# A change to a kernel

A Trainium2 kernel in raw Bass. Each change is traced through the code before it is run; then its result is given, and at the end why.

## The inputs

From the reference program:

~~~python
D_MODEL = 1024
BATCH = 1
SEQ = 256
DEPTH = 2
HEAD_DIM = 64
N_HEADS_SB = 8
N_HEADS_RET = 8
N_HEADS_SWA = 16
N_KV_SWA = 4
WINDOW = 128
Q_BLOCK = 128
RET_CHUNK = 128
ROPE_THETA = 10000.0
N_GROUPS = 4
EXPERTS_PER_GROUP = 8
N_EXPERTS = N_GROUPS * EXPERTS_PER_GROUP
TOP_K_IN_GROUP = 2
D_EXPERT = 512
MOE_BLOCK = 256
EPS = 1e-6
W_SB = N_HEADS_SB * HEAD_DIM
W_RET = N_HEADS_RET * HEAD_DIM
IN_AB = 3 * W_SB + 4 * W_RET
OUT_AB = W_SB + W_RET
W_Q_SWA = N_HEADS_SWA * HEAD_DIM
W_KV_SWA = N_KV_SWA * HEAD_DIM
IN_C = W_Q_SWA + 2 * W_KV_SWA
N_EVEN = (DEPTH + 1) // 2
N_ODD = DEPTH // 2
kernel_name = 'hybrid_sb_retnet_swa_hmoe'
_drawn_inputs = setup_inputs
def setup_inputs(seed: int = 0) -> dict:
    key = jax.random.key(seed)
    ks = jax.random.split(key, 20)
    f32 = jnp.float32
    nrm = lambda k, shape, fan_in: jax.random.normal(k, shape, f32) * (fan_in ** -0.5)
    return {
        'x': jax.random.normal(ks[0], (BATCH, SEQ, D_MODEL), f32),
        'attn_norm_g': 1.0 + 0.02 * jax.random.normal(ks[1], (DEPTH, D_MODEL), f32),
        'ffn_norm_g': 1.0 + 0.02 * jax.random.normal(ks[2], (DEPTH, D_MODEL), f32),
        'w_in_ab': nrm(ks[3], (N_EVEN, D_MODEL, IN_AB), D_MODEL),
        'w_out_ab': nrm(ks[4], (N_EVEN, OUT_AB, D_MODEL), OUT_AB),
        'ret_gn_g': 1.0 + 0.02 * jax.random.normal(ks[5], (N_EVEN, W_RET), f32),
        'w_in_c': nrm(ks[6], (N_ODD, D_MODEL, IN_C), D_MODEL),
        'b_in_c': 0.02 * jax.random.normal(ks[7], (N_ODD, IN_C), f32),
        'sinks': 0.5 * jax.random.normal(ks[8], (N_ODD, N_HEADS_SWA), f32),
        'w_out_c': nrm(ks[9], (N_ODD, W_Q_SWA, D_MODEL), W_Q_SWA),
        'b_out_c': 0.02 * jax.random.normal(ks[10], (N_ODD, D_MODEL), f32),
        'w_group': nrm(ks[11], (DEPTH, D_MODEL, N_GROUPS), D_MODEL),
        'w_expert_router': nrm(ks[12], (DEPTH, D_MODEL, N_EXPERTS), D_MODEL),
        'w_gate': nrm(ks[13], (DEPTH, N_EXPERTS, D_MODEL, D_EXPERT), D_MODEL),
        'w_up': nrm(ks[14], (DEPTH, N_EXPERTS, D_MODEL, D_EXPERT), D_MODEL),
        'w_down': nrm(ks[15], (DEPTH, N_EXPERTS, D_EXPERT, D_MODEL), D_EXPERT),
        'final_norm_g': 1.0 + 0.02 * jax.random.normal(ks[16], (D_MODEL,), f32),
    }
def setup_inputs(seed=0):
    import zlib
    import numpy as np
    out = dict(_drawn_inputs(seed))
    spreads = {}
    factors = {'sinks': 4.896, 'final_norm_g': 2.864}
    for name, (base, spread) in spreads.items():
        noise = np.random.default_rng([zlib.crc32(name.encode()), seed]).standard_normal(out[name].shape)
        drawn = base * np.exp(spread * noise) if base else spread * noise
        out[name] = __import__('jax').numpy.asarray(drawn.astype(out[name].dtype))
    for name, factor in factors.items():
        out[name] = (out[name] * factor).astype(out[name].dtype)
    return out
~~~

## The kernel

This version passes the check below. Parts that the changes do not touch are left out, as marked.

~~~python
from contextlib import ExitStack
import numpy as np
import concourse.bass as bass
from concourse import mybir
F32 = mybir.dt.float32
I32 = mybir.dt.int32
ALU = mybir.AluOpType
ACT = mybir.ActivationFunctionType
AX_X = mybir.AxisListType.X
P = 128
D = 1024
S = 256
NB = S // P
KD = D // P
HD = 64
HALF = 512
DEPTH = 2
SB_HEADS = 8
SB_GROUPS = SB_HEADS // 2
RET_HEADS = 8
TRI = 384
AB_IN = 7
AB_UNITS = AB_IN + 2
SWA_HEADS = 16
KV_HEADS = 4
C_IN = 3
# ... lines 27 to 32 stand in the diff
PER_GROUP = EXPERTS // GROUPS
DE = 512
MH = DE // P
CAP = 32
QUAD = P // CAP
PASSES = S // CAP
QUADS = EXPERTS // QUAD
QUAD_UNITS = 3 * QUAD
ROUTER = GROUPS + EXPERTS
RING = 7
LOOP = 8
PARKED = 3
UNIT = 4096
SPARE = 4
HALF_UNIT = UNIT // 2
EARLY_LOADS = 1
EARLY_UPS = ({6: (0, 1)}, {4: (0, 2), 6: (1, 3)})
SECOND_QUAD = (1, 4)
PER_QUAD = 5
LOGIT_PITCH = 64
# ... lines 53 to 63 left out
def by_chunk(rows):
    return rows.reshape(-1, P, KD).transpose(1, 0, 2).reshape(P, -1)
def chunk_columns(w):
    return np.ascontiguousarray(w.reshape(D, P, KD).transpose(0, 2, 1).reshape(D, D))
def out_units_by_halves(w):
# ... lines 69 to 74 stand in the diff
    return np.ascontiguousarray(w.reshape(DEPTH, QUADS, QUAD, P, KD, DE).transpose(0, 1, 3, 4, 2, 5))
def column_units(w, cols):
    return np.ascontiguousarray(np.stack([w[:, c:c + HALF].reshape(P, KD, HALF) for c in cols]))
def rotary_columns(w):
    cols = np.arange(AB_IN * HALF)
    order = [[j + i for i in (0, 2, 1, 3)] for j in range(0, RET_HEADS, 4)]
    for u in (3, 4):
        unit = [u * HALF + h * HD + half * (HD // 2) + np.arange(HD // 2) for four in order for half in range(2) for h in four]
# ... lines 83 to 92 left out
    before = (p < c).astype(f32)
# ... lines 94 to 106 left out
    one, other = np.arange(PER_GROUP)[:, None], np.arange(PER_GROUP)[None, :]
    ahead_of = np.where(other < one, -LEAST, np.where(other > one, 0, BIG))
    row = np.concatenate([np.arange(1, CAP + 1), np.arange(FAR, FAR + CAP), ahead_of.reshape(-1)])
# ... lines 110 to 114 left out
def hybrid_trunk(nc, b_in_c, sinks, w_gate, w_up, w_down, xT, w_ab, w_c, wo_ab, wo_c, gain_table, early_table,
                 late_table, decay_table, rope_table, out):
    ctx = ExitStack()
    with ctx:
# ... lines 119 to 123 left out
        hT = sb("hT", [P, KD, S])
# ... lines 125 to 130 left out
        ones = sb("ones", [P, P])
# ... lines 132 to 146 left out
        def flat(v):
            return v.rearrange("p a b -> p (a b)")
# ... lines 149 to 210 left out
        pos[0] = UNIT
        pick, pick_w = carve(NB, P), carve(NB, P)
        e_h, e_hT = carve(DE), carve(MH, P)
        pick_wT = carve(S)
# ... lines 215 to 221 stand in the diff
        outT = squared
        spent = [0]
# ... lines 224 to 235 left out
        g_ahead = small(NB * GROUPS, GROUPS)
# ... lines 237 to 240 left out
        more = small(PASSES - 1)
# ... lines 242 to 248 left out
        ident, before, neg_from = spot["ident"], spot["before"], spot["neg_from"]
# ... lines 250 to 255 left out
        bank = [ctx.enter_context(nc.psum_tensor(f"bank{i}", [P, HALF], F32)) for i in range(8)]
# ... lines 257 to 266 left out
        squares = sem("squares")
        summed = sem("summed")
        dve_chunks = sem("dve_chunks")
# ... lines 270 to 293 left out
        moe = []
        for l in range(DEPTH):
# ... lines 296 to 298 left out
            m["landed"] = [sem(f"m{l}_landed{i}") for i in range(LOOP)]
            moe.append(m)
        out_v = out.rearrange("(p k) n -> p k n", k=KD)
        FIRST_CHUNKS = [slice(0, 2), slice(2, 4), slice(4, KD)]
        wo_c_v = wo_c.rearrange("(u c p) n -> u p c n", u=2, p=P)
        H_BANKS = [0, 1, 2, 3]
# ... lines 305 to 312 stand in the diff
            return t.rearrange("p (c n) -> p c n", c=4)
        def home(s):
            return ring[:, s, :] if s < RING else arena[:, spare(s - RING):spare(s - RING) + UNIT]
        def homes(s, n):
            return store[:, s * UNIT:(s + n) * UNIT]
        def slot_in(s):
# ... lines 319 to 324 stand in the diff
            if l == 0:
                return lambda c, k: slot_halves(s)[:, k // 4, c, k % 4 * P:(k % 4 + 1) * P]
            return lambda c, k: slot_out(s)[:, c, k * P:(k + 1) * P]
        LOOP_SLOTS = [[3, 4, 5, 6, RING + 3, 0, 1, 2]] * DEPTH
        PARK_SLOTS = [RING, RING + 1, RING + 2]
# ... lines 330 to 332 left out
        def ring_place(i, j):
            if i == 0:
                v, turns = (j if j < LOOP else j - PARKED), 0
            else:
                which, t = i
                v, turns = FIRST_RING + which * QUAD_UNITS + j, 3 * t
            return v % LOOP, v // LOOP + 1 + turns
        def singly(i):
            return i == 0 or isinstance(i[1], int) and i == (0, 0)
        def landing(i, j):
            if singly(i):
                return ring_place(i, j)
            if i[0] == 0 and j >= QUAD_UNITS - 2:
                return ring_place((0, 0), j)[0], i[1] + 3
            if i[0] == 0 and j in (QUAD + 2, QUAD + 3):
                return ring_place((0, 0), QUAD + 2)[0], i[1] + 2
            return ring_place(i, j - j % QUAD)
# ... lines 350 to 370 left out
        def chunk_of(banks, k):
            return bank[banks[k % 4]][:, (k // 4) * S:(k // 4 + 1) * S]
        SQUARES = [0, KD, 2 * KD, 2 * KD + KD // 2, 3 * KD + KD // 2]
        SCALED = SQUARES
# ... lines 375 to 380 stand in the diff
        def hr_bank(b, high):
            return bank[(7, 4)[b] if high else 4 + b]
        SEVENS = (2, 5, 6, C_LOW, C_HIGH)
        SEVEN_BANKS = {2: (0, 1, 3), 5: (2, 3, 1), 6: (0, 1, 2), C_LOW: (2, 3, 4), C_HIGH: (0, 1, 2)}
        PRODUCTS, TURNS, KEPT = 6, 3, 3
        LO, HI = slice(0, S), slice(S, HALF)
        def x_quarter(l, b, high):
            chunks = slice(high, KD, 2) if l else slice(4 * high, 4 * high + 4)
# ... lines 389 to 391 left out
        def w_quarter(u, high, right):
            unit = slot_in(u % RING if u < AB_UNITS else c_slot(u - AB_UNITS))
# ... lines 394 to 399 left out
        def _(sp):
# ... lines 401 to 407 left out
            def load(l, quad, j, k):
                sp.dma_start(home(LOOP_SLOTS[l][k]), units(l, quad, j)).then_inc(moe[l]["landed"][k], 16)
            def first(l, j):
                load(l, 0, j, ring_place(0, j)[0])
            def part_of_up(l, j, lo, hi, last=False):
                k = ring_place(0, j)[0]
                sp.dma_start(home(LOOP_SLOTS[l][k])[:, lo:hi], units(l, 0, j)[:, lo:hi]).then_inc(
                    moe[l]["landed"][k] if last else early_up[EARLY_UPS[l][j][0]], 16)
            def park(l, n):
                sp.dma_start(home(PARK_SLOTS[n]), units(l, 0, 2 * QUAD + n)).then_inc(parked[n], 16)
            def experts(l):
# ... lines 419 to 422 left out
                sp.dma_start(flat(hT[:]), last_rows[:, 0:HALF_UNIT]).then_inc(m["low_landed"], 16)
                sp.wait_ge(m["low_used"], 1)
                sp.dma_start(home(LOOP_SLOTS[l][0])[:, 0:HALF_UNIT], last_rows[:, HALF_UNIT:UNIT]).then_inc(m["landed"][0], 16)
                sp.wait_ge(m["low_used"], 2)
                k = ring_place((0, 0), 0)[0]
                sp.dma_start(home(LOOP_SLOTS[l][k])[:, 0:HALF_UNIT], units(l, 1, 0)[:, 0:HALF_UNIT]).then_inc(early_up[1], 16)
                sp.wait_ge(m["used"], 1)
                sp.dma_start(home(LOOP_SLOTS[l][k])[:, HALF_UNIT:UNIT], units(l, 1, 0)[:, HALF_UNIT:UNIT]).then_inc(m["landed"][k], 16)
# ... lines 431 to 437 left out
                last = sp.value_load(rounds[0:1, l, 1:2], min_val=QUADS - 1, max_val=QUADS * PASSES - 1)
                half = sp.value_load(rounds[0:1, l, 3:4], min_val=QUADS // 2 - 1, max_val=QUADS * PASSES // 2 - 1)
                def last_units(quad, k):
                    src = units_of(l, quad, QUAD_UNITS - 2, 2)
                    sp.dma_start(home(LOOP_SLOTS[l][k]), src[:, 0:UNIT]).then_inc(m["landed"][k], 16)
                    for lo, landed in ((0, m["low_landed"]), (HALF_UNIT, m["landed"][k + 1])):
                        sp.dma_start(home(LOOP_SLOTS[l][k + 1])[:, lo:lo + HALF_UNIT],
                                     src[:, UNIT + lo:UNIT + lo + HALF_UNIT]).then_inc(landed, 16)
# ... lines 446 to 494 left out
            last = experts(0)
# ... lines 496 to 543 left out
            def link(op):
                steps[0] += 1
                op.then_inc(pool_step, 1)
                pool.wait_ge(pool_step, steps[0])
# ... lines 548 to 571 left out
            def experts(l):
                m = moe[l]
                def weighted(i):
                    pool.tensor_tensor(quad_rows(pick_w), quad_rows(pick), of_quad(gate_all, i % QUADS),
                                       ALU.mult).then_inc(m["pick_w"], 1)
                pool.wait_ge(once["gates"], l + 1)
                weighted(0)
                pool.wait_ge(once["rounds"], l + 1)
                n = pool.value_load(rounds[0:1, l, 0:1], min_val=QUADS, max_val=QUADS * PASSES)
                with pool.Fori(1, n) as i:
                    pool.wait_ge(m["pick"], i + 1)
                    pool.wait_ge(m["pickT"], i)
                    weighted(i)
# ... lines 585 to 603 left out
        def _(act):
            steps = [0]
            def link(op):
                steps[0] += 1
                op.then_inc(act_step, 1)
                act.wait_ge(act_step, steps[0])
# ... lines 610 to 647 left out
            def keep(u, dst, part):
                l = u // AB_UNITS
                b, cols = ((0, LO), (0, HI), (1, HI))[part]
# ... lines 651 to 699 left out
            for j in range(2):
                act.wait_ge(ab["ret_o"], 2 * j + 2)
                act.activation(flat(r_oT[:, 2 * j:2 * j + 2, :]), bank[4 + j][:], ACT.Copy).then_inc(ab["oT"], 1)
# ... lines 703 to 709 left out
            def experts(l):
# ... lines 711 to 715 left out
                act.activation(chunk_of(H_BANKS, KD - 1), hT[:, KD - 1, :], ACT.Copy).then_inc(h_put, 1)
                tokens_out(l)
                def silu(i, first=False):
                    act.wait_ge(m["used"], PER_QUAD * i + 2)
# ... lines 720 to 725 left out
                def copy_hidden(i):
                    act.wait_ge(m["h_turned"], i + 1)
                    act.activation(flat(e_hT), bank[6][:], ACT.Copy).then_inc(m["hT"], 1)
                def copy_high(i):
                    act.wait_ge(m["used"], PER_QUAD * i)
                    act.activation(flat(e_y[:, 4:8, :]), bank[5][:], ACT.Copy).then_inc(m["y_high"], 1)
                def copy_weights(i):
                    act.wait_ge(m["pickT"], i)
                    act.activation(pick_wT, bank[7][:, 0:S], ACT.Copy).then_inc(m["pickT_sb"], 1)
                def take_first(part):
                    chunks, at = FIRST_GATHERS[part]
                    act.wait_ge(m["gathered"], part + 1)
                    act.activation(flat(xeT[:, chunks[0]:chunks[-1] + 1, :]), bank[at][:, 0:P * len(chunks)],
                                   ACT.Copy).then_inc(m["xe_high"], 1)
                def take_high(i):
                    act.wait_ge(m["gathered"], 2 * i + 6)
                    act.activation(flat(xeT[:, 4:8, :]), bank[5][:], ACT.Copy).then_inc(m["xe_high"], 1)
# ... lines 743 to 757 left out
                last = act.value_load(rounds[0:1, l, 1:2], min_val=QUADS - 1, max_val=QUADS * PASSES - 1)
# ... lines 759 to 766 left out
                copy_weights(last)
                act.wait_ge(m["pickT"], n)
                for pair in range(2):
                    op = act.activation(flat(last_wT[:, 2 * pair:2 * pair + 2, :]), bank[4 + pair][:], ACT.Copy)
# ... lines 771 to 791 stand in the diff
                act.wait_ge(done, n)
                for j in range(2):
                    op = act.activation(flat(dst[:, 2 * j:2 * j + 2, :]), bank[banks[j]][:], ACT.Copy, scale=scale)
                op.then_inc(signal, 1)
# ... lines 796 to 807 left out
            def copy_even(pair):
# ... lines 809 to 811 left out
                act.activation(c_pT[:, 0, :], bank[C_TURN_BANK][:, 0:TRI], ACT.Copy).then_inc(cc["pT_even"], 1)
            def attended(pair):
                act.wait_ge(cc["o"], pair + 1)
                act.activation(attT[:, pair, :], bank[C_VALUE_BANK][:, 0:S], ACT.Copy).then_inc(cc["att"], 1)
# ... lines 816 to 838 left out
                    turn_in(cc["q_turned"], 2, c_qT[1], (4, 5), -(HD ** -0.5), cc["q"])
            copy_even(SWA_HEADS // 2 - 1)
# ... lines 841 to 847 stand in the diff
            act.activation(sq_sum[:, 0:HD], bank[4][:, 0:HD], ACT.Sqrt, bias=eps[:, 0:1]).then_inc(ms_out, 1)
            for k in ACT_LAST[1:]:
                scale_out(4, k)
            for j in range(1, KD // 2, 2):
                act.wait_ge(out_ready, j + 1)
                act.dma_start(out_v[:, j:KD:4, :], outT[:, j:KD:4, :]).then_inc(out_done, 16)
        @block.tensor
        def _(pe):
# ... lines 856 to 877 left out
            def stay_busy(n, lhsT, rhs):
                for _ in range(n):
                    pe.matmul(bank[7][:, 0:rhs.shape[1]], lhsT, rhs, start=True, stop=True)
            def stay_warm(dst, n):
# ... lines 882 to 888 stand in the diff
                    pe.wait_ge(w_landed[s], 16 * (u // RING + 1))
                if u in (2, 3):
# ... lines 891 to 912 left out
            def product(dst, x, w, start=False, ks=range(4)):
                for k in ks:
                    op = pe.matmul(dst, x[:, k, :], w[:, k, :], start=(start and k == 0), stop=(k == 3),
                                   skip_group_check=True)
                return op
            def three_products(u):
                at, l = SEVENS.index(u), u // AB_UNITS
                sums, pair = (bank[j] for j in SEVEN_BANKS[u][0:2])
# ... lines 921 to 934 left out
                product(sums[:, LO], x_quarter(l, 0, 0), w_quarter(u, 0, 0), start=True).then_inc(sevens["product"], 1)
# ... lines 936 to 940 left out
                product(sums[:, LO], rest, w_mixed[u]).then_inc(sevens["product"], 1)
# ... lines 942 to 986 left out
            def stick_sums(g):
# ... lines 988 to 991 left out
                for s in range(2):
                    dst, t = bank[4 + 2 * (g % 2) + s], sb_w[:, 2 * (g % 2) + s, :]
                    for cols, src, m in (((0, S), (0, S), neg_from), ((P, S), (S, TRI), neg_ones[:]),
                                         ((S, TRI), (S, TRI), neg_from)):
                        op = pe.matmul(dst[:, cols[0]:cols[1]], m, t[:, src[0]:src[1]], start=False, stop=True,
                                       skip_group_check=True)
# ... lines 998 to 1051 left out
            def out_proj(l, t, unit, part, steps=range(32)):
                for step in steps:
                    k, c = divmod(step, 4)
                    op = pe.matmul(chunk_of(H_BANKS, k), unit(c, k), t[:, 4 * part + c, :],
                                   start=(part == 0 and c == 0 and k < 4), stop=(part == 1 and c == 3),
                                   skip_group_check=True)
                return op
            def logits_of(l, k):
# ... lines 1060 to 1062 left out
                for b in range(NB):
                    lo = b * LOGIT_PITCH
                    op = pe.matmul(bank[LOGIT_BANK][:, lo:lo + ROUTER], hT[:, k, b * P:(b + 1) * P],
                                   router[:, l, k, :], start=(k == 0 and b == 0), stop=(k == KD - 1),
                                   skip_group_check=True)
# ... lines 1068 to 1124 left out
            def experts(l):
# ... lines 1126 to 1128 left out
                pe.matmul(ranked_in[0], ranker[:], one[:, 0:EXPERTS], start=False, stop=True,
                          skip_group_check=True).then_inc(once["ranked"], 1)
                pe.matmul(ranked_in[1], ranker[:], one[:, EXPERTS:NB * EXPERTS], start=True, stop=False, skip_group_check=True)
# ... lines 1132 to 1138 stand in the diff
                        for k in range(4):
                            for b in range(NB):
# ... lines 1141 to 1143 left out
                def gather_first(part):
                    chunks, at = FIRST_GATHERS[part]
# ... lines 1146 to 1170 left out
                def four(place, kind, dst, lhsT, steps, cols, part=None):
                    def slot(j):
                        return LOOP_SLOTS[l][ring_place(place, j)[0]]
                    unit = {}
                    for s in range(QUAD if kind == 2 else 0):
# ... lines 1176 to 1186 stand in the diff
                        pe.wait_ge(m["low_landed"], 16 * (place[1] + EARLY_LOADS))
                    for q in range(*(part or (steps,))):
                        c = QUAD * kind + q // 2
                        if kind < 2 and q % 2 == 0 and (singly(place) or q == 0 or q == 4 and kind == 1 and place[0] == 0):
                            k, loads = landing(place, c)
                            pe.wait_ge(m["landed"][k], 16 * loads)
                            if place != 0 and singly(place) and c == 0:
                                which, loads = SECOND_QUAD
                                pe.wait_ge(early_up[which], 16 * (loads if l else 1))
                            if place == 0 and c in EARLY_UPS[l]:
                                which, loads = EARLY_UPS[l][c]
                                pe.wait_ge(early_up[which], 16 * loads)
                        for s in range(QUAD):
                            rows = slice(s * CAP, (s + 1) * CAP)
                            if kind < 2:
# ... lines 1202 to 1210 stand in the diff
                def halves(place, kind, dst, ready=()):
                    for high in range(2):
                        for signal, count in ready[high:high + 1]:
                            pe.wait_ge(signal, count)
                        four(place, kind, dst, xeT, KD, slice(0, DE), part=(4 * high, 4 * high + 4)).then_inc(m["used"], 1)
# ... lines 1216 to 1220 left out
                    op.then_inc(m["pickT"], 1)
                def combine(i):
# ... lines 1223 to 1247 stand in the diff
                    for e in range(QUAD):
                        for b in range(NB):
                            for s in range(QUAD):
                                op = pe.matmul(of_block(bank[4 + e // 2], 2 * (e % 2) + b)[s * CAP:(s + 1) * CAP, :],
                                               pick_w[:, b, e * CAP:(e + 1) * CAP], ident, start=True, stop=True)
                    op.then_inc(m["pickT"], 1)
                def last_combine(e):
                    pe.wait_ge(m["y_high"], n + e)
# ... lines 1256 to 1265 stand in the diff
                    if final:
                        combine(i)
                        last_weights()
                        stay_busy(24, ident, ones[:])
                    if first:
# ... lines 1271 to 1276 left out
                        pe.transpose(bank[FULLEST_BANK][0:1, FULLEST:FULLEST + P], fullest, ident).then_inc(once["fullest_row"], 1)
                    else:
                        pe.wait_ge(m["hT"], i)
                        halves(place, 0, bank[6], ready=((m["xe"], i + 3), (m["xe_high"], i + 3)))
                        pe.wait_ge(m["pickT_sb"], i)
                    halves(place, 1, bank[7])
                    if not first:
                        pe.wait_ge(m["y_low"], i)
                        pe.wait_ge(m["y_high"], i)
# ... lines 1286 to 1297 left out
                        pe.wait_ge(h_put, KD * (l + 1))
                    if not first and not final:
# ... lines 1300 to 1310 stand in the diff
                    four(place, 2, bank[4], e_hT, MH, slice(0, HALF))
                    four(place, 2, bank[5], e_hT, MH, slice(HALF, D)).then_inc(m["used"], 1)
# ... lines 1313 to 1316 left out
                last = pe.value_load(rounds[0:1, l, 1:2], min_val=QUADS - 1, max_val=QUADS * PASSES - 1)
                half = pe.value_load(rounds[0:1, l, 3:4], min_val=QUADS // 2 - 1, max_val=QUADS * PASSES // 2 - 1)
# ... lines 1319 to 1324 left out
            for b in range(NB):
                for i, k in enumerate(C_CHUNKS):
# ... lines 1327 to 1331 left out
                    if b == 0 and i % 2:
                        pe.wait_ge(dve_chunks, i // 2 + 1)
# ... lines 1334 to 1377 left out
            def swa_values(pair):
                cols = slice(pair // 2 * HD, (pair // 2 + 1) * HD)
# ... lines 1380 to 1440 left out
            out_chunk(SWA_HEADS // 2 - 2, 7, KD).then_inc(cc["rows_used"], 1)
            pe.wait_ge(cc["att"], SWA_HEADS // 2)
            out_proj_high(1, attT, out_rows(1, c_slot(4)), cc["out"], range(3, 4))
            experts(1)
            sums = ((0, squares, 1), (4, squares, 2), (1, squares, 3), (3, dve_chunks, 5), (5, squares, 4), (2, squares, 5),
                    (7, dve_chunks, 6), (6, squares, 6))
            for i, (k, done, count) in enumerate(sums):
                pe.wait_ge(done, count + (SQUARES[4] if k in ACT_LAST else 0))
                for s in range(QUAD):
                    op = pe.matmul(bank[4][s * CAP:(s + 1) * CAP, 0:HD], ones[:, 0:CAP], squared[:, k, s * HD:(s + 1) * HD],
# ... lines 1451 to 1458 left out
        def _(dve):
            steps = [0]
            def link(op):
                steps[0] += 1
                op.then_inc(dve_step, 1)
                dve.wait_ge(dve_step, steps[0])
            def sum_squares(k):
                if k == 1:
                    dve.wait_ge(squares, 2)
                    dve.tensor_tensor(sq_sum[:], squared[:, 0, :], squared[:, 1, :], ALU.add).then_inc(dve_step, 1)
                    steps[0] += 1
                if k > 1:
                    dve.wait_ge(squares, k + 1)
# ... lines 1472 to 1478 left out
            def mean_out(n, t):
                dve.wait_ge(ms_done, n + 1)
                dve.tensor_scalar(ms[:, n, :], t[:, SUMS:SUMS + NB], EPS, None, ALU.add).then_inc(ms_out, 1)
# ... lines 1482 to 1484 left out
            def sum_x(l):
                whole, rest, high, apart = x_sums[l]
                dve.wait_ge(scaled, SCALED[2] + len(ACT_CHUNKS) if l else KD)
# ... lines 1488 to 1570 left out
            def shift(v):
                dst = (r_qT, r_kT)[v]
                dve.wait_ge(ab["roped"], v + 1)
                for frm, to, chunk, cols, sign in ((0, 1, 0, slice(S, HALF), ALU.add), (2, 3, 0, slice(S, HALF), ALU.add),
                                                   (1, 0, 1, slice(0, S), ALU.subtract), (3, 2, 1, slice(0, S), ALU.subtract)):
                    rows, at = slice(frm * CAP, (frm + 1) * CAP), slice(to * CAP, (to + 1) * CAP)
# ... lines 1577 to 1628 left out
            for b in range(NB):
# ... lines 1630 to 1635 left out
                rows = heads_of[0][:, b * RET_HEADS:(b + 1) * RET_HEADS, :]
                dve.tensor_tensor(rows, rows, spread(gn_rstd[:, b], HD), ALU.mult).then_inc(ab["gn"], 1)
# ... lines 1638 to 1648 left out
            def mixer_out(l, done):
                for k in range(KD):
                    dve.wait_ge(done, k + 1)
                    residual(k, H_BANKS, bias=l == 1)
                    if k < KD - 1:
                        dve.wait_ge(h_done, KD * l + k + 1)
                        dve.tensor_copy(chunk_of(H_BANKS, k), hT[:, k, :]).then_inc(h_put, 1)
# ... lines 1656 to 1658 left out
            def experts(l):
                m = moe[l]
                dve.wait_ge(once["logits"], l + 1)
                rows = bank[LOGIT_BANK][:, 0:NB * LOGIT_PITCH].rearrange("p (b n) -> p b n", b=NB)
                def against(t, n):
                    return t.unsqueeze(2).broadcast_to([P, NB, n, n]), spread(t, n)
                def counted(t, n):
                    return t.rearrange("p (b e) j -> p b e j", b=NB)
# ... lines 1667 to 1676 stand in the diff
                                                  in1=rows[:, b, GROUPS:ROUTER].rearrange("p (g e) -> p g e", g=GROUPS),
                                                  op0=ALU.is_lt, op1=ALU.mult)
# ... lines 1679 to 1695 left out
                def take_first(part):
                    chunks, at = FIRST_GATHERS[part]
                    dve.wait_ge(m["gathered"], part + 1)
                    dve.tensor_copy(flat(xeT[:, chunks[0]:chunks[-1] + 1, :]), bank[at][:, 0:P * len(chunks)]).then_inc(m["xe"], 1)
# ... lines 1700 to 1728 left out
                def take_low(i):
                    dve.wait_ge(m["gathered"], 2 * i + 5)
                    dve.tensor_copy(flat(xeT[:, 0:4, :]), bank[4][:]).then_inc(m["xe"], 1)
                def hidden(i, scale=None):
                    dve.wait_ge(m["silu"], i + 1)
                    dve.wait_ge(m["used"], PER_QUAD * i + 4)
# ... lines 1735 to 1739 left out
                def copy_low(i):
                    dve.wait_ge(m["used"], PER_QUAD * i)
                    dve.tensor_copy(flat(e_y[:, 0:4, :]), bank[4][:]).then_inc(m["y_low"], 1)
# ... lines 1743 to 1771 left out
                last = dve.value_load(rounds[0:1, l, 1:2], min_val=QUADS - 1, max_val=QUADS * PASSES - 1)
                with dve.Fori(1, last) as i:
                    copy_low(i)
                    one_hot(i + 1)
                    hidden(i)
# ... lines 1777 to 1783 stand in the diff
            for k in DVE_CHUNKS:
                op = dve.tensor_copy(hT[:, k, :], chunk_of(H_BANKS, k))
            link(op)
            for k in DVE_CHUNKS:
                op = dve.scalar_tensor_tensor(out=squared[:, k, :], in0=hT[:, k, :], scalar=1.0 / D, in1=hT[:, k, :],
                                              op0=ALU.mult, op1=ALU.mult)
            link(op)
            link(dve.tensor_tensor(sq_sum[:], squared[:, 2, :], squared[:, 6, :], ALU.add))
            link(dve.tensor_tensor(sq_sum[:], sq_sum[:], squared[:, 3, :], ALU.add))
            link(dve.tensor_tensor(sq_sum[:], sq_sum[:], squared[:, 7, :], ALU.add))
            for i, k in enumerate(ACT_CHUNKS):
                dve.wait_ge(squares, SQUARES[2] + i + 1)
                op = dve.tensor_tensor(sq_sum[:], sq_sum[:], squared[:, k, :], ALU.add)
                if i < KD // 2 - 1:
                    link(op)
            op.then_inc(summed, 1)
# ... lines 1800 to 1833 left out
            def query_block(u, b):
                signal = sevens["kept_last"] if b else sevens["whole"]
                dve.wait_ge(signal, SEVENS.index(u) + 1)
                cols = C_COLS[u - AB_UNITS]
# ... lines 1838 to 1897 left out
                inverse(pair)
            copy_odd(SWA_HEADS // 2 - 1)
            mixer_out(1, cc["out"])
            experts(1)
            for k in DVE_LAST:
                op = dve.tensor_copy(hT[:, k, :], chunk_of(H_BANKS, k))
            link(op)
            for k in DVE_LAST:
                dve.scalar_tensor_tensor(out=squared[:, k, :], in0=hT[:, k, :], scalar=1.0 / D, in1=hT[:, k, :],
                                         op0=ALU.mult, op1=ALU.mult).then_inc(dve_chunks, 1)
            for k in DVE_LAST:
                op = dve.tensor_scalar(hg[:, k, :], hT[:, k, :], gains[:, 4, k:k + 1], None, ALU.mult)
            op.then_inc(dve_step, 1)
# ... lines 1911 to 1923 left out
def kernel(**inputs):
    import concourse.bacc as bacc
    from concourse.bass_utils import run_bass_kernel_spmd
    nc = bacc.Bacc("TRN2", target_bir_lowering=False, num_devices=1, dynamic_dma_scratch_size=1024)
# ... lines 1928 to 1934 stand in the diff
    arrays["wo_ab"], arrays["wo_c"] = (chunk_columns(np.asarray(inputs[n])[0]) for n in ("w_out_ab", "w_out_c"))
    arrays["wo_ab"] = out_units_by_halves(arrays["wo_ab"])
    arrays["gain_table"], arrays["early_table"], arrays["late_table"], arrays["decay_table"] = tables(
# ... lines 1938 to 1944 left out
~~~

## The check

Each version is built for the chip and then run in the instruction-level simulator with its race detector on. The run must end, and the outputs must be finite and agree with the reference within bounds. A version can fail by a data race, a semaphore race, a deadlock, NaN or inf, wrong values, a read of memory that it has not written, or a refusal by the build. The simulator fills memory that was never written with NaN and refuses most reads of bytes that still belong to an earlier tile. The race detector takes semaphore waits and drains, with what follows from them, as order. Queue order serves between TensorE's matmuls and transposes, except in the row-tile case below; on another engine it does not order a compute instruction's write after an earlier compute instruction's read, whatever the distance. It also counts as data races, when nothing orders them, two engines on one PSUM bank and 32-partition quadrant, reads included; two matmuls from different row tiles of one tiling mode into one bank and quadrant; and two Pool instructions in which different Q7 cores both read or both write the same 16 partitions, the cores being counted from each operand's start partition. A wait on an engine's compute instruction covers its earlier compute instructions. Most reads of SBUF or PSUM bytes last written under another tensor's name are refused, padding included.

## Change 1, to the kernel above

~~~diff
--- before.py
+++ after.py
@@ -27,6 +27,7 @@
 C_UNITS = C_IN + 2
 C_COLS = [2 * HALF, 0, HALF]
 C_CHUNKS = [0, 2, 4, 6, 1, 3, 5, 7]
+DOWN_CHUNKS = ((0, 1, 4, 5), (2, 3, 6, 7))
 C_LOW, C_HIGH = AB_UNITS + 1, AB_UNITS + 2
 EXPERTS = 32
 GROUPS = 4
@@ -69,6 +70,10 @@
     return np.ascontiguousarray(w.reshape(2, 4, P, 2, HALF).transpose(0, 2, 3, 1, 4).reshape(2, P, UNIT))
 def down_by_chunk(w):
     return np.ascontiguousarray(w.reshape(DEPTH, EXPERTS, DE, P, KD).swapaxes(3, 4).reshape(DEPTH, EXPERTS, DE, D))
+def halves_aside(w):
+    chunks = [k for half in DOWN_CHUNKS for k in half]
+    w = w.reshape(DEPTH, EXPERTS, P, MH, KD, P)[:, :, :, :, chunks]
+    return np.ascontiguousarray(w.reshape(DEPTH, EXPERTS, P, MH, 2, HALF).swapaxes(3, 4))
 def experts_aside(w):
     return np.ascontiguousarray(w.reshape(DEPTH, QUADS, QUAD, P, UNIT).swapaxes(2, 3))
 def chunks_aside(w):
@@ -215,7 +220,7 @@
         assert pos[0] <= DESK_END
         e_y = hg[:].rearrange("p k n -> p (k n)")[:, 0:D].rearrange("p (k c) -> p k c", k=KD)
         xeT = hg[:].rearrange("p k n -> p (k n)")[:, D:D + KD * P].rearrange("p (k n) -> p k n", k=KD)
-        early_rows = [flat(hT[:])[:, 0:D], flat(hT[:])[:, D:2 * D]]
+        early_columns = flat(hT[:])[:, 0:HALF_UNIT].rearrange("p (q c) -> p q c", q=MH)
         last_y = xeT.rearrange("p (e j) n -> p e j n", e=QUAD)
         last_wT = e_y.rearrange("p (e j) n -> p e (j n)", e=QUAD)
         squared = hr[:].rearrange("p b k c -> p (b k c)").rearrange("p (k n) -> p k n", k=KD)
@@ -305,8 +310,9 @@
         C_IN_BANKS = [[6, 7], [2, 3], [0, 1]]
         C_TURN_BANK, C_VALUE_BANK = 6, 7
         LAST_BANKS = [4, 5, 6, 7]
+        HALF_BANKS = [LAST_BANKS[3], LAST_BANKS[1]]
         LOGIT_BANK, SUM_BANK, FULLEST_BANK = 6, 7, 5
-        RANKS, FULLEST, SUMS = 2 * LOGIT_PITCH, 256, 448
+        RANKS, FULLEST, APART, SUMS = 2 * LOGIT_PITCH, 256, 384, 448
         def as_in(t):
             return t.rearrange("p (k n) -> p k n", k=KD)
         def as_out(t):
@@ -319,6 +325,8 @@
             return as_in(home(s))
         def slot_out(s):
             return as_out(home(s))
+        def down_columns(s):
+            return home(s).rearrange("p (h q c) -> p q h c", h=2, q=MH)
         def slot_halves(s):
             return home(s).rearrange("p (h c n) -> p h c n", h=2, c=4)
         def out_rows(l, s):
@@ -375,6 +383,7 @@
         ACT_CHUNKS, DVE_CHUNKS = (0, 4, 1, 5), (2, 6, 3, 7)
         assert C_CHUNKS == [k for both in zip(ACT_CHUNKS, DVE_CHUNKS) for k in both]
         C_PIECES = [slice(0, 2), slice(2, 4), slice(4, KD)]
+        EARLY_COPIES, EARLY_SQUARES = (0, 4), (0, 4, 1)
         ACT_LAST, DVE_LAST = (0, 4, 1, 5, 2, 6), (3, 7)
         FIRST_GATHERS = [((0,), 4), ((1,), 5), ((2,), 7), ((3,), 4), ((4, 5), 5), ((6, 7), 7)]
         ranked_in = [bank[LOGIT_BANK][:, RANKS:RANKS + EXPERTS], bank[7][:, 0:EXPERTS]]
@@ -771,21 +780,33 @@
                 op.then_inc(m["pickT_sb"], 1)
                 silu(last)
                 copy_hidden(last)
-                for e in range(QUAD):
+                for e in range(QUAD - 1):
                     act.wait_ge(m["used"], PER_QUAD * (last + 1) + e)
                     act.activation(flat(last_y[:, e]), bank[LAST_BANKS[e]][:, 0:S], ACT.Copy).then_inc(m["y_high"], 1)
                     if l == DEPTH - 1 and e == 0:
                         act.activation(sink_neg[:, 0:1], ones[:, 0:1], ACT.Sqrt)
-                act.wait_ge(m["combined"], 1)
-            experts(0)
+                for j in range(2):
+                    act.wait_ge(m["used"], PER_QUAD * (last + 1) + QUAD - 1 + j)
+                    act.activation(last_y[:, QUAD - 1, j, :], bank[HALF_BANKS[j]][:, j * P:(j + 1) * P],
+                                   ACT.Copy).then_inc(m["y_high"], 1)
+                    if j == 0:
+                        act.wait_ge(m["combined"], 1)
+                        for k in (ACT_CHUNKS, ACT_LAST)[l]:
+                            if k in EARLY_COPIES and l == 0:
+                                act.activation(hT[:, k, :], chunk_of(H_BANKS, k), ACT.Copy)
+                            if k in EARLY_SQUARES and l == 1:
+                                square_out(k)
+                act.wait_ge(m["combined"], 2)
             def scale_out(n, k):
                 act.activation(hg[:, k, :], chunk_of(H_BANKS, k), ACT.Copy, scale=gains[:, n, k:k + 1]).then_inc(scaled, 1)
             def square_out(k):
                 act.activation(squared[:, k, :], chunk_of(H_BANKS, k), ACT.Square, scale=D ** -0.5).then_inc(squares, 1)
+            experts(0)
             for k in ACT_CHUNKS:
                 scale_out(2, k)
             for k in ACT_CHUNKS:
-                act.activation(hT[:, k, :], chunk_of(H_BANKS, k), ACT.Copy)
+                if k not in EARLY_COPIES:
+                    act.activation(hT[:, k, :], chunk_of(H_BANKS, k), ACT.Copy)
             for k in ACT_CHUNKS:
                 square_out(k)
             def turn_in(done, n, dst, banks, scale, signal):
@@ -841,7 +862,8 @@
             attended(SWA_HEADS // 2 - 1)
             experts(1)
             for k in ACT_LAST:
-                square_out(k)
+                if k not in EARLY_SQUARES:
+                    square_out(k)
             scale_out(4, ACT_LAST[0])
             act.wait_ge(ones_set, 3)
             act.wait_ge(ms_done, NORMS)
@@ -882,7 +904,7 @@
                 for _ in range(n):
                     pe.matmul(dst, ident, ones[:], start=False, stop=True, skip_group_check=True)
             pe.wait_ge(ones_set, 1)
-            stay_busy(6, ones[:], ones[:])
+            stay_busy(10, ones[:], ones[:])
             def in_proj(u):
                 s = u % RING
                 if u > 0:
@@ -1132,7 +1154,6 @@
                 pe.matmul(ranked_in[1], ones[:], one[:, 0:EXPERTS], start=False, stop=True,
                           skip_group_check=True).then_inc(once["ranked"], 1)
                 pe.wait_ge(hr_done, 8 * l + 4)
-                stay_warm(bank[4][:, 0:P], 2)
                 def gather(i):
                     pe.wait_ge(m["pick"], i + 1)
                     for high in range(2):
@@ -1176,11 +1197,11 @@
                         j = QUAD * kind + s
                         if place == 0 and j - 2 * QUAD < PARKED:
                             pe.wait_ge(parked[j - 2 * QUAD], 16 * (l + 1))
-                            unit[s] = slot_out(PARK_SLOTS[j - 2 * QUAD])
+                            unit[s] = down_columns(PARK_SLOTS[j - 2 * QUAD])
                         else:
                             k, loads = landing(place, j)
                             pe.wait_ge(m["landed"][k], 16 * loads)
-                            unit[s] = slot_out(slot(j))
+                            unit[s] = down_columns(slot(j))
                     if place == 0 and kind == 2:
                         pe.wait_ge(m["low_landed"], 16 * EARLY_LOADS)
                     if place != 0 and place[0] == 0 and kind == 2:
@@ -1202,9 +1223,9 @@
                                 at = (q % 2) * HALF_UNIT + s * DE
                                 moving = home(slot(c))[:, at:at + DE]
                             elif place == 0 and s == QUAD - 1:
-                                moving = (*early_rows, unit[s][:, 0, :], unit[s][:, 1, :])[q][:, cols]
+                                moving = (early_columns[:, q, :], unit[s][:, q, 0, :])[cols.start // HALF]
                             else:
-                                moving = unit[s][:, q, cols]
+                                moving = unit[s][:, q, cols.start // HALF, :]
                             op = pe.matmul(dst[rows, :], lhsT[:, q, rows], moving,
                                            start=(q == 0), stop=(q == steps - 1))
                     return op
@@ -1223,25 +1244,34 @@
                     pe.wait_ge(m["y_low"], i)
                     pe.wait_ge(m["y_high"], i)
                     pe.wait_ge(m["pickT_sb"], i)
-                    for k in range(KD):
-                        pe.matmul(chunk_of(H_BANKS, k), e_y[:, k, :], pick_wT, start=False, stop=False,
+                    for i in range(KD):
+                        pe.matmul(chunk_of(H_BANKS, DOWN_CHUNKS[i // 4][i % 4]), e_y[:, i, :], pick_wT, start=False, stop=False,
                                   skip_group_check=True)
                 def last_down(e, t):
                     k, loads = landing((0, t), 2 * QUAD + e)
-                    unit = slot_out(LOOP_SLOTS[l][ring_place((0, 0), 2 * QUAD + e)[0]])
-                    if e == QUAD - 1:
+                    unit = down_columns(LOOP_SLOTS[l][ring_place((0, 0), 2 * QUAD + e)[0]])
+                    pe.wait_ge(m["landed"][k], 16 * loads)
+                    if e == 0:
+                        pe.wait_ge(m["pickT_sb"], n)
+                    for q in range(MH):
+                        for s in range(QUAD):
+                            by_strip = unit[:, q, s // 2, :].rearrange("p (j i n) -> p i j n", j=2, i=2)
+                            op = pe.matmul(bank[LAST_BANKS[e]][s * CAP:(s + 1) * CAP, 0:S], e_hT[:, q, e * CAP:(e + 1) * CAP],
+                                           by_strip[:, s % 2], start=(q == 0), stop=(q == MH - 1))
+                    op.then_inc(m["used"], 1)
+                def last_down_half(j, t):
+                    e = QUAD - 1
+                    k, loads = landing((0, t), 2 * QUAD + e)
+                    unit = down_columns(LOOP_SLOTS[l][ring_place((0, 0), 2 * QUAD + e)[0]])
+                    if j == 0:
                         pe.wait_ge(m["low_landed"], 16 * (t + EARLY_LOADS))
                     else:
                         pe.wait_ge(m["landed"][k], 16 * loads)
-                    if e == 0:
-                        pe.wait_ge(m["pickT_sb"], n)
                     for q in range(MH):
-                        if e == QUAD - 1 and q == MH // 2:
-                            pe.wait_ge(m["landed"][k], 16 * loads)
-                        by_strip = unit[:, q, :].rearrange("p (j s n) -> p s j n", j=2, s=QUAD)
                         for s in range(QUAD):
-                            op = pe.matmul(bank[LAST_BANKS[e]][s * CAP:(s + 1) * CAP, 0:S], e_hT[:, q, e * CAP:(e + 1) * CAP],
-                                           by_strip[:, s], start=(q == 0), stop=(q == MH - 1))
+                            op = pe.matmul(bank[HALF_BANKS[j]][s * CAP:(s + 1) * CAP, j * P:(j + 1) * P],
+                                           e_hT[:, q, e * CAP:(e + 1) * CAP], unit[:, q, j, s * P:(s + 1) * P],
+                                           start=(q == 0), stop=(q == MH - 1))
                     op.then_inc(m["used"], 1)
                 def last_weights():
                     pe.wait_ge(m["pick_w"], n)
@@ -1256,10 +1286,15 @@
                     for j in range(2):
                         for s in range(QUAD):
                             rows = slice(s * CAP, (s + 1) * CAP)
-                            op = pe.matmul(chunk_of(H_BANKS, s + 4 * j), last_y[rows, e, j, :], last_wT[rows, e, :],
-                                           start=False, stop=e == QUAD - 1, skip_group_check=True)
-                    if e == QUAD - 1:
-                        op.then_inc(m["combined"], 1)
+                            pe.matmul(chunk_of(H_BANKS, s + 4 * j), last_y[rows, e, j, :], last_wT[rows, e, :],
+                                      start=False, stop=False, skip_group_check=True)
+                def last_combine_half(j):
+                    pe.wait_ge(m["y_high"], n + QUAD - 1 + j)
+                    for s in range(QUAD):
+                        rows = slice(s * CAP, (s + 1) * CAP)
+                        op = pe.matmul(chunk_of(H_BANKS, DOWN_CHUNKS[j][s]), last_y[rows, QUAD - 1, j, :],
+                                       last_wT[rows, QUAD - 1, :], start=False, stop=True, skip_group_check=True)
+                    op.then_inc(m["combined"], 1)
                 def quad(i, place, first=False, second=False, final=False):
                     if not first:
                         turn_weights(i)
@@ -1300,11 +1335,15 @@
                         combine(i)
                     pe.wait_ge(m["hT"], i + 1)
                     if final:
-                        for e in range(QUAD):
+                        for e in range(QUAD - 1):
                             last_down(e, half)
                             if e:
                                 last_combine(e - 1)
-                        last_combine(QUAD - 1)
+                        last_down_half(0, half)
+                        last_combine(QUAD - 2)
+                        last_combine_half(0)
+                        last_down_half(1, half)
+                        last_combine_half(1)
                         return
                     pe.wait_ge(m["xe"], i + 4)
                     pe.wait_ge(m["xe_high"], i + 4)
@@ -1667,10 +1706,12 @@
                 def of_rank(rank, n):
                     return rank.unsqueeze(2).broadcast_to([P, NB, GROUPS, n])
                 link(dve.tensor_copy(g_log, rows[:, :, 0:GROUPS]))
-                link(dve.tensor_tensor(counted(g_ahead, GROUPS), rows[:, :, 0:GROUPS].unsqueeze(2).broadcast_to([P, NB, GROUPS, GROUPS]),
+                g_apart = bank[LOGIT_BANK][:, APART:APART + NB * GROUPS * GROUPS].rearrange(
+                    "p (b e j) -> p b e j", b=NB, e=GROUPS)
+                link(dve.tensor_tensor(g_apart, rows[:, :, 0:GROUPS].unsqueeze(2).broadcast_to([P, NB, GROUPS, GROUPS]),
                                        spread(g_log, GROUPS), ALU.subtract))
                 g_table = ahead_of[:, 0:GROUPS, 0:GROUPS].unsqueeze(1).broadcast_to([P, NB, GROUPS, GROUPS])
-                link(dve.tensor_tensor(counted(g_ahead, GROUPS), counted(g_ahead, GROUPS), g_table, ALU.is_gt))
+                link(dve.tensor_tensor(counted(g_ahead, GROUPS), g_apart, g_table, ALU.is_gt))
                 link(dve.tensor_reduce(flat(g_rank), g_ahead, AX_X, ALU.add))
                 for b in range(NB):
                     op = dve.scalar_tensor_tensor(out=e_own[:, b], in0=spread(g_rank[:, b], PER_GROUP), scalar=0.5,
@@ -1777,7 +1818,7 @@
                     take_low(i + 1)
                 copy_low(last)
                 hidden(last)
-                dve.wait_ge(m["combined"], 1)
+                dve.wait_ge(m["combined"], 2)
             experts(0)
             for k in DVE_CHUNKS:
                 dve.tensor_scalar(hg[:, k, :], chunk_of(H_BANKS, k), gains[:, 2, k:k + 1], None, ALU.mult).then_inc(dve_chunks, 1)
@@ -1928,7 +1969,7 @@
     arrays = {f"in_{name}": np.ascontiguousarray(inputs[name]) for name in _INS}
     for name in ("w_gate", "w_up"):
         arrays["in_" + name] = chunks_aside(np.asarray(inputs[name])).reshape(DEPTH, QUADS, P, QUAD * UNIT)
-    arrays["in_w_down"] = experts_aside(down_by_chunk(np.asarray(inputs["w_down"]))).reshape(DEPTH, QUADS, P, QUAD * UNIT)
+    arrays["in_w_down"] = experts_aside(halves_aside(down_by_chunk(np.asarray(inputs["w_down"])))).reshape(DEPTH, QUADS, P, QUAD * UNIT)
     arrays["xT"] = np.ascontiguousarray(np.asarray(inputs["x"])[0].T.reshape(P, KD, S))
     arrays["w_ab"] = column_units(rotary_columns(np.asarray(inputs["w_in_ab"])[0]), range(0, AB_IN * HALF, HALF))
     arrays["w_c"] = np.ascontiguousarray(column_units(np.asarray(inputs["w_in_c"])[0], C_COLS)[:, :, C_CHUNKS])
~~~

### Trace

1. The hunks in order.
- `DOWN_CHUNKS = ((0,1,4,5),(2,3,6,7))`; `halves_aside` reorders the `w_down` unit to (h, q, 512).
- `early_rows` becomes `early_columns`, the first 2048 elements of `hT` as [q=4, 512].
- `HALF_BANKS = [7, 5]`; `APART = 384` in bank 6; `down_columns` view; `EARLY_COPIES (0,4)`, `EARLY_SQUARES (0,4,1)`.
- ScalarE `experts`: the last expert is copied in two halves; early copies or squares follow `combined >= 1`; final wait is `combined >= 2`; `experts(0)` moves below the defs; later loops skip the early chunks.
- TensorE: `stay_busy` 6 to 10; `stay_warm(bank[4]...)` removed; `four`, `combine`, `last_down` take the new layout; new `last_down_half`, `last_combine_half`; new final order.
- VectorE: `g_apart` in bank 6; final wait is `combined >= 2`.
- Host: `halves_aside` applied.

2. Layout. After `down_by_chunk` a column is k*128+p. `halves_aside` picks chunks 0,1,4,5,2,3,6,7, reshapes to [P, MH, 2, 512] and swaps to [P, 2, MH, 512]. `down_columns` reads "(h q c)", which agrees. In `four`, `cols.start // HALF` selects h, so bank 4 holds chunks 0,1,4,5 and bank 5 holds 2,3,6,7. `e_y[:, i]` therefore carries `DOWN_CHUNKS[i // 4][i % 4]`, the target used in `combine`. The loop variable `i` shadows the argument only after the three waits, harmlessly.

3. First quad, s = 3. The DMA `flat(hT[:]) <- last_rows[:, 0:HALF_UNIT]` now carries h=0 for all q, read as `early_columns[:, q, :]`. The second DMA puts h=1 in the first half of slot `LOOP_SLOTS[l][0]`; `ring_place(0, 11)` gives v=8, k=0, and `unit[s][:, q, 0, :]` is offset q*512 in that half. The waits on `low_landed` and `landed[0]` are unchanged. The tuple builds two views and uses one. Both halves match their source.

4. `last_down`, e = 0..2. `unit[:, q, s//2, :]` split as (j i n) has chunk `DOWN_CHUNKS[s//2][2j+i]`, with i = s%2. s=0: 0,4; s=1: 1,5; s=2: 2,6; s=3: 3,7. That is s+4j, the chunk `last_combine` adds into. The moving operand is [j=2 step 256, n=128], the same rank as before.

5. `last_down_half`. `last_units` loads the last unit by halves: lo=0 on `low_landed` (h=0), lo=2048 on `landed[k+1]` (h=1). j=0 and j=1 wait on exactly those, with the old counts. Strip s of half j is `DOWN_CHUNKS[j][s]`, as in `last_combine_half`. j=0 writes bank 7 columns 0:128, j=1 bank 5 columns 128:256, and ScalarE copies those ranges. Each strip has its own quadrant and `start=(q == 0)`.

6. Counts. With U = 5*(last+1): `used` reaches U, U+1, U+2 for e = 0,1,2, then U+3 and U+4 for the halves; ScalarE waits U+3+j. `y_high`: after copy e it is n+e; halves give n+3 and n+4; TensorE waits n+3+j. One increment more per layer on `moe[l]` semaphores, at the end. No cycle: ScalarE waits `combined >= 1` after its `y_high` n+3 increment, and `last_down_half(1)` needs nothing from ScalarE's later work.

7. Is bank 5 free for `last_down_half(1)`? ScalarE copied e=1 out of bank 5 and incremented `y_high` to n+1; `last_combine(1)` waits `n + 1` earlier in the TensorE queue. Bank 7 for j=0 is the bank old e=3 wrote; `pickT_sb >= n` at e=0 covers `copy_weights`, and `hT >= i+1` follows `silu` and `hidden`. Both close on those waits.

8. Row tiles. The Trainium skill, PSUM — Partial Sum Buffer, states that different row tiles may not access one bank at the same time and that software must synchronise them. The moving rows are `slice(s*CAP, (s+1)*CAP)`, so s is the row tile, 32 rows each, and each output `chunk_of(H_BANKS, k)` spans 128 partitions of bank k%4.
Old `last_combine`: chunk s+4j, bank s. Row tile s always wrote bank s, never another.
New `last_combine_half(0)`: s=0 chunk 0 bank 0; s=1 chunk 1 bank 1; s=2 chunk 4 bank 0; s=3 chunk 5 bank 1.
Row tiles 0 and 2 both write bank 0, all four quadrants; row tiles 1 and 3 both write bank 1. Does anything order them? The loop body holds only `pe.matmul`; the one wait, `y_high >= n+3`, stands before the loop, and the increment is on the last matmul only. The columns differ (0:256 and 256:512), but the conflict is by bank and quadrant. All four have the same 32-row tiling. The check denies queue order across row tiles, so this is a race on every schedule, met in layer 0 at s=2.
`last_combine_half(1)` repeats it: chunks 2,3,6,7 go to banks 2,3,2,3, with s=0 into bank 2 also differing from the row tile 2 that `last_combine(2)` used there. `skip_group_check=True` is named for the accumulation group; no printed line makes it an ordering.

9. Early ScalarE reads. After `combined >= 1` ScalarE reads chunks 0,4 (bank 0) in layer 0, and 0,4,1 (banks 0,1) in layer 1. TensorE afterwards writes bank 5 and banks 2,3, so there is no shared bank. VectorE holds at `combined >= 2`. The order of `squares` increments stays 0,4,1,5,2,6, matching `sums`, whose matmuls write bank 4, last read by the e=0 copy that `y_high >= n` covered. `square_out` is defined before `experts(0)` is called. `squared` aliases `hr`, read by `gather`, which `combined` covers as earlier TensorE work.

10. `g_apart`. Columns 384:416 of bank 6, fp32, clear of logits 0:128 and ranks 128:160. The subtract has one PSUM input (`rows`), the `is_gt` has one (`g_apart`); both are linked, and all 32 columns are written before the read. VectorE already read bank 6 at that point; later TensorE writes to `ranked_in[0]` need `one`, whose waits are in lines left out.

11. Removed `stay_warm`: no wait or increment goes with it. It wrote bank 4 with `start=False`; the flags of the following gathers are left out. The four extra `stay_busy` matmuls write bank 7 behind `ones_set`, in queue order.

12. Weighing. Layout, counts and bank hand-overs close in steps 2 to 7 and 9 to 10. Step 8 shows two matmuls of different row tiles in one bank and quadrant with no wait between, in layer 0's last combine, certain on every schedule and ahead of any output comparison. The forecast is a data race of the PSUM row-tile kind in `last_combine_half(0)`.

Verdict before the run: it fails with a data race (chance of passing: 7 in 100).

### Result

The version failed with a data race.

~~~text
PsumBankConflict: PSUM bank conflict (core 0): PE WRITE(bank0) and the earlier PE WRITE(bank0) both use PSUM bank 0, partitions 0-31, and nothing orders them: the earlier instruction is PE instruction #1563 and engine PE is only synchronized with PE instructions through #1554. PSUM collision: two Tensor Engine matmuls from different row tiles (stationary operands at SBUF partitions 0 and 64, tiling mode 32x128) write the same PSUM bank quadrant (partitions 0-127 and 0-127) without ordering. The PE array runs different row tiles of one tiling mode concurrently; on trn2 this is NRT error 1004 (PSUM_COLLISION) at 4 or more fp32 columns per matmul and silently wrong sums at 1-2 columns.
Prior Instruction I-2853 :  PE Matmult wait:S[m0_y_high]>=R[PE_tmp_2850] out=[dt.float32@bank0_set:[[512, 128], [1, 256]]] in=[dt.float32@hg_set+768:[[2048, 32], [1, 256]], dt.float32@hg_set+1792:[[2048, 32], [1, 128]]] start_tensor_calc=False stop_tensor_calc=True tile_size=(32, 128) tile_position=(0, 0) 
Current Instruction I-2855 :  PE Matmult out=[dt.float32@bank0_set+256:[[512, 128], [1, 256]]] in=[dt.float32@hg_set+131840:[[2048, 32], [1, 256]], dt.float32@hg_set+132864:[[2048, 32], [1, 128]]] start_tensor_calc=False stop_tensor_calc=True tile_size=(32, 128) tile_position=(64, 0) 
~~~

## Trying a fix

Step 8 found this: instructions I-2853 and I-2855 are `last_combine_half(0)` at s=0 and s=2, row tiles 0 and 64 in bank 0; `last_combine_half(1)` has the slip too. Each bank needs one row tile, so half `j` must own strips 2j and 2j+1.

~~~diff
--- before.py
+++ after.py
@@ -788,5 +788,6 @@
                 for j in range(2):
                     act.wait_ge(m["used"], PER_QUAD * (last + 1) + QUAD - 1 + j)
-                    act.activation(last_y[:, QUAD - 1, j, :], bank[HALF_BANKS[j]][:, j * P:(j + 1) * P],
+                    rows = slice(2 * j * CAP, 2 * (j + 1) * CAP)
+                    act.activation(flat(last_y[rows, QUAD - 1]), bank[HALF_BANKS[j]][rows, 0:S],
                                    ACT.Copy).then_inc(m["y_high"], 1)
                     if j == 0:
@@ -1269,8 +1270,8 @@
                         pe.wait_ge(m["landed"][k], 16 * loads)
                     for q in range(MH):
-                        for s in range(QUAD):
-                            op = pe.matmul(bank[HALF_BANKS[j]][s * CAP:(s + 1) * CAP, j * P:(j + 1) * P],
-                                           e_hT[:, q, e * CAP:(e + 1) * CAP], unit[:, q, j, s * P:(s + 1) * P],
-                                           start=(q == 0), stop=(q == MH - 1))
+                        by_strip = unit[:, q, j, :].rearrange("p (j i n) -> p i j n", j=2, i=2)
+                        for s in (2 * j, 2 * j + 1):
+                            op = pe.matmul(bank[HALF_BANKS[j]][s * CAP:(s + 1) * CAP, 0:S], e_hT[:, q, e * CAP:(e + 1) * CAP],
+                                           by_strip[:, s % 2], start=(q == 0), stop=(q == MH - 1))
                     op.then_inc(m["used"], 1)
                 def last_weights():
@@ -1291,8 +1292,9 @@
                 def last_combine_half(j):
                     pe.wait_ge(m["y_high"], n + QUAD - 1 + j)
-                    for s in range(QUAD):
-                        rows = slice(s * CAP, (s + 1) * CAP)
-                        op = pe.matmul(chunk_of(H_BANKS, DOWN_CHUNKS[j][s]), last_y[rows, QUAD - 1, j, :],
-                                       last_wT[rows, QUAD - 1, :], start=False, stop=True, skip_group_check=True)
+                    for c in range(2):
+                        for s in (2 * j, 2 * j + 1):
+                            rows = slice(s * CAP, (s + 1) * CAP)
+                            op = pe.matmul(chunk_of(H_BANKS, s + 4 * c), last_y[rows, QUAD - 1, c, :],
+                                           last_wT[rows, QUAD - 1, :], start=False, stop=True, skip_group_check=True)
                     op.then_inc(m["combined"], 1)
                 def quad(i, place, first=False, second=False, final=False):
~~~

Row tile s now writes only bank s, as in `last_combine`. Half 0 finishes chunks 0, 1, 4 and 5, so the early ScalarE reads keep banks 0 and 1 to themselves. Waits and increments stay the same. Each copy takes the 64 partitions just written, columns 0:256. What remains is a fault the race hid, in the early squares or in a left-out line; a pass is likely. Chance of passing: 86 in 100.

The patched version passed the check.

The run confirms that the race is gone and that it hid no second fault that the check sees; the patched version was not run on a chip. The patch cures the fault: each row tile of `last_combine_half` keeps to its own bank, in both halves, with no wait added. The early ScalarE reads and the split by halves stay. Given up is the spread of each half over four strips: two strips now carry it. No other place needs mending.

## Why change 1 failed

The rule that decides is in the Trainium skill, PSUM — Partial Sum Buffer: matmuls from different row tiles must not access one PSUM bank at the same time, and the hardware leaves it to software to order them.

Before the change `last_combine` wrote chunk `s + 4 * j`, so row tile s wrote only bank s and no wait was needed.

A chip would be harmed: the skill gives error 1004 at 4 or more fp32 columns, and these matmuls write 256 (not run on a chip).

The trace in hindsight. Step 8 decided it, and its mapping of the first half to banks 0, 1, 0, 1 holds. Its second fault, banks 2, 3, 2, 3 for j=1, was not reached by the failing run; the patched version lacks it too. One clause of step 8 misleads: s=0 of j=1 in bank 2 does not race with `last_combine(2)`, because its wait `y_high >= n+4` follows a ScalarE copy that waited for `last_down_half(1)`, which covers the earlier TensorE instructions. The crossings that step 8 did not name are in the first half: `y_high >= n+3` reaches back only to `last_down_half(0)`, issued before `last_combine(2)`, so row tile 0 of `last_combine(2)` and s=2 of `last_combine_half(0)` both write bank 0 unordered, and row tile 1 of `last_combine(2)` and s=3 of `last_combine_half(0)` both write bank 1 unordered. The patch removes those pairs as well. Steps 10 and 11 rested partly on left-out lines, as did step 7's closure for bank 7 and step 9's `gather` read of `hr`. The patched version keeps `g_apart`, the removal of `stay_warm` and the early reads of step 9, and passed with them, though no run tested any of them alone.

To carry over. When a change remaps which output chunk a matmul on a 32-row slice accumulates into, list row tile against PSUM bank for every trip. Two row tiles of one tiling mode on one bank and quadrant need a semaphore wait or a drain between them, even at disjoint columns.
